# A change to a kernel

A Trainium2 kernel in raw Bass. Each change is traced through the code before it is run; then its result is given, and at the end why.

## The inputs

From the reference program:

~~~python
D_MODEL = 1024
BATCH = 1
SEQ = 256
DEPTH = 1
GRID_W = 64
CTX_LEN = 256
N_MOD = 6
NORM_EPS = 1e-6
MIX_WIDTH = D_MODEL
RET_HEADS = 4
RET_WIDTH = MIX_WIDTH // 2
RET_DV = RET_WIDTH // RET_HEADS
RET_DK = RET_DV // 2
RET_CHUNK = 128
DIFF_HEADS = 4
DIFF_WIDTH = MIX_WIDTH - RET_WIDTH
DIFF_DV = DIFF_WIDTH // DIFF_HEADS
DIFF_D = DIFF_DV // 2
Q_BLOCK = 128
ROPE_DIM = RET_DK
ROPE_BASE = 10000.0
RET_QK_COLS = RET_HEADS * RET_DK
IN_SPLITS = (RET_QK_COLS, 2 * RET_QK_COLS, 2 * RET_QK_COLS + RET_WIDTH, 2 * RET_QK_COLS + 2 * RET_WIDTH, 2 * RET_QK_COLS + 2 * RET_WIDTH + DIFF_WIDTH, 2 * RET_QK_COLS + 2 * RET_WIDTH + 2 * DIFF_WIDTH)
IN_COLS = 2 * RET_QK_COLS + 2 * RET_WIDTH + 3 * DIFF_WIDTH
PEER_HEADS = 8
PEER_NKEYS = 128
PEER_N_EXPERTS = PEER_NKEYS * PEER_NKEYS
PEER_QDIM = 256
PEER_HALF = PEER_QDIM // 2
PEER_TOPK = 16
PEER_BLOCK = 128
D_PLE = 256
D_MIX = 2 * D_MODEL
GM_WIDTH = D_MIX // 2
GM_HEADS = 8
GM_HEAD_DIM = GM_WIDTH // GM_HEADS
def setup_inputs(seed=0):
    out = dict(first_inputs(seed))
    for name, value in second_inputs(seed + 1).items():
        if name != "x":
            out[name + "_2"] = value
    return out
def setup_inputs(seed=0):
    import zlib
    import numpy as np
    out = dict(_drawn_inputs(seed))
    spreads = {}
    factors = {'norm1_g': 8.0,
     'norm2_g': 8.0,
     'ret_norm_g': 8.0,
     'diff_qk_norm_g': 8.0,
     'diff_lambda': 5.666,
     'diff_norm_g': 31.422,
     'peer_w_query': 3.233,
     'peer_sub_keys': 3.243,
     'peer_u': 3.617,
     'peer_v': 3.233,
     'gm_ln_g_2': 91.11,
     'gm_ln_b_2': 200.0,
     'conv_b_2': 29.878,
     'ple_norm_2': 200.0,
     'ple_b_gate_2': 200.0,
     'ffn1_norm_2': 8.0,
     'mix_norm_2': 4.573,
     'gm_b_s_2': 28.2,
     'gm_out_norm_2': 8.0,
     'dt_bias_2': 3.046,
     'a_log_2': 4.511,
     'd_skip_2': 52.971,
     'ssm_norm_2': 8.0,
     'ffn2_norm_2': 8.0,
     'p_2': 2.884,
     'ple_w_gate_2': 4.152,
     'ple_w_proj_2': 2.893}
    for name, (base, spread) in spreads.items():
        noise = np.random.default_rng([zlib.crc32(name.encode()), seed]).standard_normal(out[name].shape)
        drawn = base * np.exp(spread * noise) if base else spread * noise
        out[name] = __import__('jax').numpy.asarray(drawn.astype(out[name].dtype))
    for name, factor in factors.items():
        out[name] = (out[name] * factor).astype(out[name].dtype)
    return out
~~~

## The kernel

This version passes the check below. Parts that the changes do not touch are left out, as marked.

~~~python
from contextlib import ExitStack
import numpy as np
import concourse.bass as bass
from concourse import mybir
F32 = mybir.dt.float32
F32R = mybir.dt.float32r
BF16 = mybir.dt.bfloat16
U32 = mybir.dt.uint32
ALU = mybir.AluOpType
ACT = mybir.ActivationFunctionType
AXX = mybir.AxisListType.X
MUL, ADD, SUB, MAX, MIN, EQ = ALU.mult, ALU.add, ALU.subtract, ALU.max, ALU.min, ALU.is_equal
EPS = 1e-6
LAM_INIT = 0.8 - 0.6 * 1.0
NEG = -3.0e38
CH = 2048
NRAW = 4
HF = CH // 2
NH = 3
AHEAD = 2
NQ = 4
QI = 128 // NQ
# ... lines 23 to 36 left out
class Queue:
    def __init__(self, sem, serial):
        self.sem, self.serial, self.n, self.ops, self.seen = sem, serial, 0, [], {}
    def last(self):
        return (self.sem, self.n)
    def do(self, fn, after=(), alone=False):
        waits = []
        own = [self.last()] if self.serial and self.n and not alone else []
        for s, v in own + [t for t in after if t is not None]:
            if self.seen.get(s.name, 0) < v:
                self.seen[s.name] = v
                waits.append((s, v))
        self.n += 1
        self.ops.append((waits, fn, self.sem, 1))
        return (self.sem, self.n)
    def dma(self, sem, fn, after=()):
        self.ops.append((list(after), fn, sem, 16))
# ... lines 54 to 58 left out
def bc(ap, axis, n):
    a = ap.unsqueeze(axis)
    shape = list(a.shape)
    shape[axis] = n
    return a.broadcast_to(shape)
def program(nc, wall, cols_d, rows_d, bigrows_d, dist_d, x_d, ctx_d, pT_d, gws_d, out_d, n_chunks):
    with ExitStack() as es:
        def sb(name, *shape, dt=F32):
            return es.enter_context(nc.sbuf_tensor(name, [128, *shape], dt))
        def sem(name):
            return es.enter_context(nc.semaphore(name))
        V, A, P, T = (Queue(sem("s_v"), True), Queue(sem("s_a"), True), Queue(sem("s_p"), True),
                      Queue(sem("s_t"), False))
        def tt(out, a, b, op, after=(), q=V):
            return q.do(lambda e: e.tensor_tensor(out, a, b, op), after)
        def ts(out, a, s1, s2=None, op0=MUL, op1=None, after=(), q=V):
            if op1 is None:
                return q.do(lambda e: e.tensor_scalar(out, a, s1, None, op0), after)
            return q.do(lambda e: e.tensor_scalar(out, a, s1, s2, op0, op1), after)
        def stt(out, a, s, b, op0=MUL, op1=ADD, after=()):
            return V.do(lambda e: e.scalar_tensor_tensor(out, a, s, b, op0, op1), after)
        def cp(out, a, after=(), q=V):
            return q.do(lambda e: e.tensor_copy(out, a), after)
        def red(out, a, op=ADD, after=()):
            return V.do(lambda e: e.tensor_reduce(out, a, AXX, op), after)
        def rcp(out, a, after=()):
            return V.do(lambda e: e.reciprocal(out, a), after)
        def mset(ap, c, after=(), q=P):
            return q.do(lambda e: e.memset(ap, c), after)
        def act(out, a, func, scale=1.0, bias=None, acc=None, after=()):
            if bias is None:
                if acc is None:
                    return A.do(lambda e: e.activation(out, a, func, scale=scale), after)
                return A.do(lambda e: e.activation(out, a, func, scale=scale, accum_out=acc), after)
            if acc is None:
                return A.do(lambda e: e.activation(out, a, func, bias=bias, scale=scale), after)
            return A.do(lambda e: e.activation(out, a, func, bias=bias, scale=scale, accum_out=acc), after)
        def pe(mms, after=()):
            def go(e):
                for o, l, r, st, sp in mms:
                    last = e.matmul(o, l, r, start=st, stop=sp, skip_group_check=True)
                return last
            return T.do(go, after)
        def petr(trs, after=()):
# ... lines 103 to 107 left out
        PB = [es.enter_context(nc.psum_tensor(f"pb{i}", [128, 512], F32)) for i in range(8)]
# ... lines 109 to 111 left out
        HX = sb("HX", 2, 8, 256, dt=F32R)
        HC = sb("HC", 2, 8, 256, dt=F32R)
# ... lines 114 to 116 left out
        modT = sb("modT", 48, 2)
# ... lines 118 to 120 left out
        def col(name):
            return cols[:, COFF[name][0]:COFF[name][1]]
        def row(name):
            return rows[:, ROFF[name][0]:ROFF[name][1]]
        ident = col("ident")
# ... lines 126 to 128 left out
            def get(self, *shape, dt=None):
                n = 1
                for s in shape:
                    n *= s
                v = ar[:, self.at:self.at + n]
                self.at += n
                assert self.at <= AW, self.at
                if dt is not None:
                    v = v.bitcast(dt)
                if len(shape) == 2:
                    v = v.rearrange("p (a b) -> p a b", a=shape[0])
                if len(shape) == 3:
                    v = v.rearrange("p (a b c) -> p a b c", a=shape[0], b=shape[1])
                return v
# ... lines 143 to 151 left out
        IN, XIN = (s_in, 32), (s_x, 32)
        class Stream:
            n = made = 0
            ready, freed = {}, {}
            lo = V
        def split_next():
# ... lines 158 to 160 left out
            src = raw[:, n % NRAW, (u % 2) * HF:(u % 2 + 1) * HF]
            land = (s_raw[n % NRAW], 16 * (n // NRAW + 1))
            old = Stream.freed.get(u - NH)
            ta = act(w_hi[:, u % NH, :], src, ACT.Copy, after=[land, old])
# ... lines 165 to 176 left out
        def mm3(out, l, r, start, stop):
            return [(out, l[0], r[0], start, False), (out, l[0], r[1], False, False),
                    (out, l[1], r[0], False, stop)]
        def hi_lo(hi, lo, full, after):
            ta = act(hi, full, ACT.Copy, after=after)
            return tt(lo, full, hi.bitcast(F32), SUB, after=list(after) + [ta])
        def barrier():
            ends = [q.last() for q in (V, A, P, T) if q.n]
            return ends
        a1 = Arena()
        ctx = a1.get(2, 1024)
        scr = a1.get(1024)
        xn = a1.get(4, 1024)
# ... lines 190 to 195 left out
        kTr = a2.get(2, 512)
# ... lines 197 to 205 left out
        def pj(i, a, b):
            if i < 2:
                return pjx[:, i, a:b]
            o = CTX_AT[a // 512]
            return pjc[:, i - 2, a + o:b + o]
        lg = sm[:, 0:8]
        sa, sb_, sc, sd = sm[:, 8:24], sm[:, 24:40], sm[:, 40:56], sm[:, 56:57]
        lam = sm[:, 57:58]
        dma_early = []
        def softplus_neg(out, a, t1, t2, t3, sign, n_after=()):
# ... lines 216 to 218 left out
            ta = act(t1, t1, ACT.Exp, scale=-1.0, after=[tv])
            ts(t2, t1, 1.0, op0=ADD, after=[ta])
            tv = V.last()
            ta = act(t3, t2, ACT.Ln, after=[tv])
# ... lines 223 to 234 left out
        for h in range(4):
# ... lines 236 to 240 left out
            ta = act(mtmp[:, 1, :], dist[:, 3, :], ACT.Exp, scale=lb)
# ... lines 242 to 245 left out
        tv = red(sa[:, 0:2], mtmp[:, 0, 0:128].rearrange("p (a b) -> p a b", a=2))
        ta = act(sa[:, 0:2], sa[:, 0:2], ACT.Exp, after=[tv])
        tt(lam, sa[:, 0:1], sa[:, 1:2], SUB, after=[ta])
        t_lam = ts(lam, lam, LAM_INIT, op0=ADD)
        c2 = col("c2")
        mfree = [None] * 4
        ta = act(c2, c2, ACT.Silu, after=[IN])
        c4 = HX[:, :, :, :].rearrange("p a k t -> p (a k t)")[:, 0:1024].rearrange("p (k m) -> p k m", k=8)
        tz = V.do(lambda e: e.memset(HX[:, :, :, :].bitcast(F32).rearrange("p a k t -> p (a k t)")[:, 0:1024], 0.0))
        c2v = c2.rearrange("p (k j) -> p k j", j=2)
        t_c = hi_lo(c4[:, :, 0:2], c4[:, :, 2:4], c2v, [ta, tz])
        for g in range(12):
            for hh in range(4):
                w, rdy, u = half()
                wv = view(w, "p (k n) -> p k n", k=2)
                mms = []
                for kk in range(2):
                    for part in range(2):
                        mms.append((PB[g % 4][:, :], c4[:, 2 * hh + kk, :], wv[part][:, kk, :],
                                    hh == 0 and kk == 0 and part == 0, hh == 3 and kk == 1 and part == 1))
                Stream.freed[u] = tp = pe(mms, [rdy, t_c, mfree[g % 4]])
            mfree[g % 4] = act(mrow[0:4, g, :], PB[g % 4][0:4, :], ACT.Copy, after=[tp])
        pm = PB[4][:, 0:192].rearrange("p (n j) -> p n j", j=4)
        tp = petr([(pm[:, n, :], mrow[0:4, n // 4, (n % 4) * 128:(n % 4 + 1) * 128], ident[0:4, 0:4])
                   for n in range(48)], [A.last(), IN])
        for j in range(2):
# ... lines 272 to 314 stand in the diff
        for j in range(2):
            ts(G1[:, :, j], modT[:, 8:16, j], 1.0, op0=ADD)
# ... lines 317 to 327 stand in the diff
        def heads8(ap):
            return ap.rearrange("p (h d) -> p h d", d=64)
        w5 = xn[:, 0:2, :].rearrange("p a b -> p (a b)")
        s1, s2 = w5[:, 0:512], w5[:, 512:1024]
        r8 = sa[:, 0:8]
        def qk_norm(ap, g, after):
            tt(s1, ap, ap, MUL, after=after)
            red(r8, heads8(s1))
            tv = ts(r8, r8, 1.0 / 64, EPS, MUL, ADD)
            ta = act(r8, r8, ACT.Sqrt, after=[tv])
            tt(heads8(ap), heads8(ap), bc(qkg[:, g * 64:(g + 1) * 64], 1, 8), MUL)
            rcp(r8, r8, after=[ta])
            return tt(heads8(ap), heads8(ap), bc(r8, 2, 64), MUL)
        def rope(ap, i, after):
            cs = col("cos").rearrange("p (t d) -> p t d", t=2)[:, i, :]
            sn = col("sin").rearrange("p (t d) -> p t d", t=2)[:, i, :]
            tt(heads8(s1), heads8(ap), bc(cs, 1, 8), MUL, after=after)
# ... lines 345 to 347 left out
            for b in range(2):
                for a in range(2):
                    o_, x_, s_ = tv[:, :, a, b, :], xv[:, :, a, 1 - b, :], bc(sv[:, a, b, :], 1, 8)
                    V.do(lambda e, o_=o_, x_=x_, s_=s_: e.tensor_tensor(o_, x_, s_, MUL), alone=True)
            return tt(ap, s1, s2, ADD)
        def side1():
# ... lines 354 to 370 left out
            def gather_T(z, dst, srcs):
                b = 6 + z
                tp = petr([(PB[b][:, j * 128:(j + 1) * 128], s_, ident) for j, s_ in enumerate(srcs)],
                          t_qk + [fr[z]])
                fr[z] = act(dst, PB[b][:, 0:128 * len(srcs)], ACT.Copy, after=[tp])
            for m in range(2):
                gather_T(0, qTr[:, m, :], [pj(i, m * 128, (m + 1) * 128) for i in range(2)])
                gather_T(1, kTr[:, m, :], [pj(i, 256 + m * 128, 256 + (m + 1) * 128) for i in range(4)])
                yield
            for m in range(4):
                gather_T(0, qTd[:, m, :], [pj(i, 1536 + m * 128, 1664 + m * 128) for i in range(2)])
                gather_T(1, kTd[:, m, :], [pj(i, 2048 + m * 128, 2176 + m * 128) for i in range(4)])
                yield
        steps = side1()
        Stream.lo = P
        for pos_, g in enumerate([3, 4, 0, 1, 5, 2]):
            tiles = [0, 1] if g in (2, 3) else [0, 1, 2, 3]
            for hh in range(4):
                w, rdy, u = half()
                wv = view(w, "p (k n) -> p k n", k=2)
                mms = []
                for i in tiles:
                    c0 = 256 if (g == 0 and i >= 2) else 0
                    b = PB[4 * (pos_ % 2) + i]
                    src = HX if i < 2 else HC
                    i0 = (i % 2) * 128
                    for kk in range(2):
# ... lines 398 to 404 stand in the diff
                c0 = 256 if (g == 0 and i >= 2) else 0
                o, b = pj(i, g * 512 + c0, (g + 1) * 512), PB[4 * (pos_ % 2) + i][:, c0:512]
                bankfree[(pos_ % 2, i)] = act(o, b, ACT.Silu if g == 2 else ACT.Copy, after=[tp])
            t_grp[g] = [A.last()]
        for _ in steps:
            pass
        Stream.lo = V
        t_pj = [V.last(), A.last()]
        t_qT = [A.last()]
        PT = xn[:, 0:2, :]
        yv = xn[:, 2:4, :]
        free_y = None
        t_pt = [None, None]
        used = [None, None]
        for h in range(4):
            base, m = 64 * (h % 2), h // 2
            for jj in range(2):
                b = PB[2 + jj]
                mms = []
                for j in (2 * jj, 2 * jj + 1):
                    mms.append((b[:, (j % 2) * 256:(j % 2) * 256 + 256],
                                kTr[base:base + 64, m, j * 128:(j + 1) * 128], qTr[base:base + 64, m, :], True, True))
                tp = pe(mms, t_qT + [t_pt[jj]])
                t_pt[jj] = stt(PT[:, h % 2, jj * 512:(jj + 1) * 512], b[:, :], 0.125,
                               msk[:, h, jj * 512:(jj + 1) * 512], MUL, MUL, after=[tp, used[h % 2], A.last()])
            mms = []
            for i in range(2):
                for j in range(4):
                    mms.append((PB[4 + i][:, h * 128:(h + 1) * 128],
                                PT[:, h % 2, j * 256 + i * 128:j * 256 + i * 128 + 128],
                                pj(j, 512 + h * 128, 512 + (h + 1) * 128), j == 0, j == 3))
            used[h % 2] = pe(mms, [V.last()] + t_pj)
        t_y = T.last()
        for i in range(2):
            t_yf = cp(yv[:, i, 0:512], PB[4 + i][:, :], after=[t_y])
        E = [[pj(0, 0, 512), pj(1, 0, 512)], [pj(0, 1536, 2048), pj(1, 1536, 2048)]]
# ... lines 441 to 446 stand in the diff
        s_free = [t_pt[0], t_pt[0], t_pt[0], t_pt[1]]
        def scores(n):
            h, i, r = n // 2, n % 2, n % 2
            return [pe([(PB[2 * r + p][:, :], qTd[64 * p:64 * p + 64, h, i * 128:(i + 1) * 128],
                         kTd[64 * p:64 * p + 64, h, :], True, True)], t_qT + [s_free[2 * r + p]]) for p in range(2)]
        def exps(n, tps):
            r = n % 2
            for p in range(2):
                b = PB[2 * r + p]
                m_ = mx[:, 2 * r + p:2 * r + p + 1]
                red(m_, b[:, :], MAX, after=[tps[p]])
                tv = ts(m_, m_, -0.125)
                s_free[2 * r + p] = t_e[r] = act(E[r][p], b[:, :], ACT.Exp, scale=0.125, bias=m_,
                                                 acc=sums[:, 2 * r + p:2 * r + p + 1], after=[tv, t_y])
        def combine(n):
            r = n % 2
            r_ = rr[:, 2 * r:2 * r + 2]
            rcp(r_, sums[:, 2 * r:2 * r + 2], after=[t_e[r]])
            ts(r_[:, 1:2], r_[:, 1:2], lam, -1.0, MUL, MUL)
            ts(aa[r], E[r][0], r_[:, 0:1], after=[aa_used[r]])
            return stt(aa[r], E[r][1], r_[:, 1:2], aa[r])
        def turn_a(n, tv):
            r = n % 2
            b = PB[4 + r]
            aa_used[r] = tp = petr([(b[:, j * 128:(j + 1) * 128], aa[r][:, j * 128:(j + 1) * 128], ident)
                                    for j in range(4)], [tv, tr_free[r]])
            tr_free[r] = act(aT[r], b[:, :], ACT.Copy, after=[tp, aT_used[r]])
        def weigh(n):
            h, i, r = n // 2, n % 2, n % 2
            aT_used[r] = pe([(PB[6 + i][:, h * 128:(h + 1) * 128], aT[r][:, j * 128:(j + 1) * 128],
                              pj(j, 2560 + h * 128, 2560 + (h + 1) * 128), j == 0, j == 3) for j in range(4)],
                            [tr_free[r]])
        for n in range(2):
            exps(n, scores(n))
        for n in range(8):
            tv = combine(n)
            if n < 6:
                tps = scores(n + 2)
            turn_a(n, tv)
            if n:
# ... lines 487 to 513 stand in the diff
                for i in range(2):
# ... lines 515 to 543 stand in the diff
        a5.at = 8192
        skeep = a5.get(2048)
        qT = a5.get(16, 256)
        S = a5.get(16, 128)
        assert a5.at <= 16384
        xn3 = qT.rearrange("p a b -> p (a b)")[:, 0:2048].rearrange("p (a b) -> p a b", a=2)
        scr3 = qT.rearrange("p a b -> p (a b)")[:, 2048:3072]
# ... lines 551 to 563 left out
        gate5 = a3.get(1024)
# ... lines 565 to 569 left out
        wfull = a3.get(512)
        WR = HC[:, :, :, :].rearrange("p a k t -> p (a k t)")[:, 0:2048].rearrange("p (r s n) -> p r s n", r=2, s=2)
        assert a6.at <= past_choice
        one32 = a3.get(2048)
        oneB = one32.bitcast(BF16).rearrange("p (a b c) -> p a b c", a=2, b=TB)
# ... lines 575 to 607 stand in the diff
            Stream.freed[u] = tt(skeep[:, m * HF:(m + 1) * HF], w[0].bitcast(F32), w[1].bitcast(F32), ADD,
                                 after=[rdy])
        sk = skeep.rearrange("p (m n) -> p m n", m=16)
        i16 = col("iota")[:, 0:16]
        Ss = [S, one32.rearrange("p (a b) -> p a b", a=16)]
        t_ss = []
        for i in range(2):
            for q4 in range(4):
                tp = pe([(PB[q4][:, j * 128:(j + 1) * 128], qT[:, 4 * q4 + j, i * 128:(i + 1) * 128],
                          sk[:, 4 * q4 + j, :], True, True) for j in range(4)], t_q + [V.last(), A.last()])
                t_s = act(Ss[i][:, 4 * q4:4 * q4 + 4, :].rearrange("p a b -> p (a b)"), PB[q4][:, :], ACT.Copy,
                          after=[tp])
            t_ss.append(t_s)
        def top16(jobs, after):
            for half_ in range(2):
                c_ = slice(8 * half_, 8 * half_ + 8)
                for n_, (vals, idx, src) in enumerate(jobs):
                    V.do(lambda e, v_=vals[:, c_], s_=src: e.max(v_, s_), after, alone=n_ > 0)
                for n_, (vals, idx, src) in enumerate(jobs):
                    V.do(lambda e, v_=vals[:, c_], s_=src, i_=idx[:, c_]: e.max_index(i_, v_, s_), alone=n_ > 0)
                if half_ == 0:
                    for n_, (vals, idx, src) in enumerate(jobs):
                        V.do(lambda e, v_=vals[:, c_], s_=src: e.match_replace(s_, v_, s_, NEG), alone=n_ > 0)
# ... lines 631 to 638 left out
        for i in range(2):
            Stream.lo = P
            for c in range(8 * i, 8 * i + 8):
                ps, tp = u_mm(c)
# ... lines 643 to 654 left out
            ta = act(gsel, gsel, ACT.Exp, after=[tv])
# ... lines 656 to 658 left out
            for side in range(2):
# ... lines 660 to 666 left out
                for h in range(8):
                    o_ = oh[:, h, :].rearrange("p (a b) -> p a b", a=16)
                    V.do(lambda e, o_=o_, h=h: e.tensor_tensor(o_, bc(paf[:, h, :], 2, 16), bc(i16, 1, 16), EQ),
                         alone=h > 0)
                for h in range(8):
                    o_ = oh[:, h, :].rearrange("p (a b) -> p a b", a=16)
                    V.do(lambda e, o_=o_, h=h, side=side: e.tensor_tensor(o_, o_, bc(ixf[:, 2 * h + side, :], 1, 16), MUL),
                         alone=h > 0)
# ... lines 675 to 678 left out
        for i, (src, rdy) in enumerate([(selC, sel0), (sel, sel_ready)]):
# ... lines 680 to 692 left out
        def one_hots(q, b):
# ... lines 694 to 697 left out
            tb_ = V.do(lambda e: e.tensor_tensor(oneB[:, r], bc(iota, 1, TB), bc(selT[:, 1, t0:t1], 2, 128), EQ),
                       alone=True)
# ... lines 700 to 703 left out
        def g_block(q, b, t_one, dst_free):
            r = b % 2
            mms = [(PB[6 + r][:, j * QI:(j + 1) * QI], oneB[:, r, j, :], oneA[:, r, k, j, :], k == 0, k == 2)
# ... lines 707 to 717 left out
        def make_w(c, src, t_src):
            q, i1 = c // 16, (2 * c) % QI
            wv = wfull.rearrange("p (i t) -> p i t", i=2)
# ... lines 721 to 723 left out
        def v_part(c, tw):
            for m in range(2):
                w, rdy, u = half()
                mms = []
# ... lines 728 to 733 left out
                Stream.freed[u] = afree[c % 2] = pe(mms, [rdy, tw])
        tw = make_w(0, act0[:, 0, :], t_act0)
        made = {0: one_hots(1, 0)}
        for c in range(64):
# ... lines 738 to 740 left out
            ps = None
            if 16 <= c + 1 < 64:
                ps, tu = u_mm(c + 1)
# ... lines 744 to 747 left out
            if c < 63:
                if ps is None:
                    tw = make_w(c + 1, act0[:, c + 1, :], t_act0)
                else:
                    ufree[(c + 1) % 2] = act(actb[:, (c + 1) % 2, :], ps, ACT.Gelu,
                                             after=[tu, wdone.get(c - 1)])
                    tw = make_w(c + 1, actb[:, (c + 1) % 2, :], ufree[(c + 1) % 2])
        tp = T.last()
        for i in range(2):
# ... lines 757 to 765 stand in the diff
            sg = a.get(2, 512)
            mfull = a.get(512)
# ... lines 768 to 775 stand in the diff
            bfree = [None, None]
            def gu(c):
# ... lines 778 to 784 stand in the diff
                        tv = tt(mfull, sg[:, c % 2, :], PB[b][:, :], MUL, after=[ta, tp])
                        bfree[c % 2] = hi_lo(mid[:, c % 2, 0, :], mid[:, c % 2, 1, :], mfull, [tv, dfree[c % 2]])
                return bfree[c % 2]
            def down(c, tm):
                for m in range(2):
                    w, rdy, u = half()
                    mms = []
                    for i in range(2):
                        a_ = m * 256 + i * 128
                        for hf in range(2):
                            mms += mm3(PB[2 * i + hf][:, :], [mid[:, c % 2, s_, a_:a_ + 128] for s_ in range(2)],
                                       [v_[:, hf * 512:(hf + 1) * 512] for v_ in w], c == 0 and m == 0,
                                       c == 10 and m == 1)
                    Stream.freed[u] = dfree[c % 2] = pe(mms, [rdy, tm])
            tm = gu(0)
            for c in range(11):
                nx = gu(c + 1) if c < 10 else None
                down(c, tm)
                tm = nx
# ... lines 804 to 810 stand in the diff
        u = a.get(2, 1024)
        v = a.get(2, 1024)
        z = a.get(2, 1024)
        xbT = a.get(12, 260)
        cvT = a.get(12, 256)
        big = a.get(2048)
        gw = a.get(8, 128)
        xs = a.get(2, 1024)
# ... lines 819 to 831 left out
        xn_ = xs
        scr_ = y[:, 0, :]
        lnst = a.get(16)
        tmp = a.get(3, 32)
        BIG = (s_big, 16)
# ... lines 837 to 844 stand in the diff
        t_gw = P.do(lambda e: e.affine_select(out=gw, in_=gw, pattern=[[0, 8], [1, 128]], compare_op=ALU.is_ge,
                                              fill=0.0, base=0, channel_multiplier=-1), [(s_gw, 16)])
        dtw = col("dtw").rearrange("p (k n) -> p k n", k=8)
        dtp = HC[:, :, :, :].rearrange("p a k t -> p (a k t)")[:, 0:256].rearrange("p (s k n) -> p s k n", s=2, k=8)
        t_dw = hi_lo(dtp[:, 0], dtp[:, 1], dtw, bar)
# ... lines 850 to 856 stand in the diff
                mms += mm3(PB[6][:, i * 16:(i + 1) * 16], hl(k, i), [dtp[:, s_, k, :] for s_ in range(2)],
                           k == 0, k == 7)
        t_dt = pe(mms, t_h + [t_dw])
        t_ev = {}
        def side():
            for i in range(2):
                tt(dt[:, i, :], PB[6][:, i * 16:(i + 1) * 16], row("dtb"), ADD, after=[t_dt])
            dtf = dt.rearrange("p a b -> p (a b)")
            softplus_neg(tmp[:, 0, :], dtf, tmp[:, 1, :], tmp[:, 2, :], dta.rearrange("p a b -> p (a b)"), 1)
            cp(dtf, tmp[:, 0, :])
            ta = act(an, row("alog"), ACT.Exp)
            ts(an, an, -1.0, after=[ta])
            t_dta = tt(dta, dt, bc(an, 1, 2), MUL)
            tp = pe([(PB[7][:, i * 16:(i + 1) * 16], col("tri"), dta[:, i, :], True, True) for i in range(2)], [t_dta])
            yield
            cw = col("convw").rearrange("p (m k) -> p m k", k=4)
            cb_ = col("convb")
            for m in range(12):
                tv = ts(cvT[:, m, :], xbT[:, m, 4:260], cw[:, m, 3:4], cb_[:, m:m + 1], MUL, ADD, after=[t_zero])
                for k in range(3):
                    tv = stt(cvT[:, m, :], xbT[:, m, 1 + k:257 + k], cw[:, m, k:k + 1], cvT[:, m, :])
                t_cv = act(cvT[:, m, :], cvT[:, m, :], ACT.Silu, after=[tv])
                if m == 0:
                    tv = cp(acs, PB[7][:, 0:32].rearrange("p (a b) -> p a b", a=2), after=[tp])
# ... lines 881 to 886 left out
            free = {4: None, 5: None}
# ... lines 888 to 911 left out
            for i in range(2):
                tv = ts(v[:, i, :], v[:, i, :], lnst[:, i:i + 1], op0=SUB)
                ta = act(y[:, i, :], v[:, i, :], ACT.Square, acc=lnst[:, 2 + i:3 + i], after=[tv])
            yield
            tv = ts(lnst[:, 2:4], lnst[:, 2:4], 1.0 / 1024, EPS, MUL, ADD, after=[ta])
            ta = act(lnst[:, 2:4], lnst[:, 2:4], ACT.Sqrt, after=[tv])
# ... lines 918 to 938 left out
            for h in range(16):
# ... lines 940 to 949 left out
                if h % 8 == 7:
                    s_ = slice(g_ * 512, (g_ + 1) * 512)
# ... lines 952 to 965 left out
        steps = side()
        gfree_ = [None, None]
        for gi, (name, dst, f) in enumerate([("v", v, ACT.Gelu), ("v", v, ACT.Gelu), ("u", u, ACT.Gelu),
                                             ("u", u, ACT.Gelu), ("z", z, ACT.Silu), ("z", z, ACT.Silu)]):
            b0 = 2 * (gi % 2)
            for hh in range(4):
                w, rdy, uu = half()
                wv = view(w, "p (k n) -> p k n", k=2)
                mms = []
# ... lines 975 to 987 left out
        for _ in steps:
            pass
        Stream.lo = V
        for i in range(2):
            tt(y[:, i, :], y[:, i, :], z[:, i, :], MUL, after=[t_ev["z"]])
        tp = T.last()
        sq = xdt
        for i in range(2):
            act(sq[:, i, :], u[:, i, :], ACT.Square, acc=lnst[:, 4 + i:5 + i], after=[V.last(), tp])
            for g_ in range(2):
                act(sq[:, i, g_ * 512:(g_ + 1) * 512], y[:, i, g_ * 512:(g_ + 1) * 512], ACT.Square,
                    acc=lnst[:, 6 + 2 * i + g_:7 + 2 * i + g_])
        ts(lnst[:, 4:6], lnst[:, 4:6], 1.0 / 1024, EPS, MUL, ADD, after=[A.last()])
        tv = ts(lnst[:, 6:10], lnst[:, 6:10], 1.0 / 512, EPS, MUL, ADD)
        ta = act(lnst[:, 4:10], lnst[:, 4:10], ACT.Sqrt, after=[tv])
        rcp(lnst[:, 4:10], lnst[:, 4:10], after=[ta])
        for i in range(2):
            ts(u[:, i, :], u[:, i, :], lnst[:, 4 + i:5 + i])
            for g_ in range(2):
                s_ = slice(g_ * 512, (g_ + 1) * 512)
                ts(y[:, i, s_], y[:, i, s_], lnst[:, 6 + 2 * i + g_:7 + 2 * i + g_])
        catg = col("catg")
        cat = [HX, HC]
        def out_cat(k0):
            def go(k, ps, tp):
# ... lines 1013 to 1027 stand in the diff
        xn_ = a.get(2, 1024)
        scr_ = a.get(1024)
        gt = a.get(2, 1024)
        big2 = a.get(2048)
        pT = a.get(2, 256)
# ... lines 1033 to 1041 stand in the diff
                tt(gt[:, i, s_], PB[2 * i + hf][:, :], big2[:, s_], ADD, after=[tp, (s_big, 32)])
        act(gt, gt, ACT.Sigmoid, after=[V.last()])
        pf = pT.rearrange("p a b -> p (a b)")
        pr = HC[:, :, :, :].rearrange("p a k t -> p (a k t)")[:, 0:1024].rearrange("p (s k t) -> p s k t", s=2, k=2)
# ... lines 1046 to 1052 stand in the diff
                tt(gt[:, i, s_], gt[:, i, s_], PB[4 + 2 * i + hf][:, :], MUL, after=[tp, A.last()])
            tt(x[:, i, :], x[:, i, :], gt[:, i, :], ADD)
        for i in range(2):
            act(scr_, x[:, i, :], ACT.Square, acc=rs[:, i:i + 1], after=[V.last()])
        tv = ts(rs[:, 0:2], rs[:, 0:2], 1.0 / 1024, EPS, MUL, ADD, after=[A.last()])
        ta = act(rs[:, 0:2], rs[:, 0:2], ACT.Sqrt, after=[tv])
        rcp(rs[:, 0:2], rs[:, 0:2], after=[ta])
        for i in range(2):
            stt(gt[:, i, :], x[:, i, :], rs[:, i:i + 1], big2[:, 1024:2048], MUL, MUL)
        P.dma(s_out, lambda e: e.dma_start(out_d.rearrange("(i p) d -> p i d", p=128), gt), [V.last()])
        assert Stream.n == 2 * n_chunks, Stream.n
        block = es.enter_context(nc.Block())
        @block.sync
        def _(e):
# ... lines 1067 to 1069 left out
            for n in range(n_chunks):
                if n == 2:
                    e.dma_start(x[:, :, :], x_d.rearrange("(i p) d -> p i d", p=128)).then_inc(s_x, 16)
                    e.dma_start(ctx, ctx_d.rearrange("(i p) d -> p i d", p=128)).then_inc(s_x, 16)
                if n >= NRAW:
                    for s_, v_ in released[n - NRAW]:
                        e.wait_ge(s_, v_)
                e.dma_start(raw[:, n % NRAW, :], wall[n]).then_inc(s_raw[n % NRAW], 16)
        @block.tensor
        def _(e):
            T.run(e)
        @block.scalar
        def _(e):
            A.run(e)
        @block.vector
        def _(e):
            V.run(e)
        @block.gpsimd
        def _(e):
# ... lines 1089 to 1168 left out
~~~

## The check

Each version is built for the chip and then run in the instruction-level simulator with its race detector on. The run must end, and the outputs must be finite and agree with the reference within bounds. A version can fail by a data race, a semaphore race, a deadlock, NaN or inf, wrong values, a read of memory that it has not written, or a refusal by the build. The simulator fills memory that was never written with NaN and refuses most reads of bytes that still belong to an earlier tile.

## Change 1, to the kernel above

~~~diff
--- before.py
+++ after.py
@@ -272,43 +272,48 @@
             tt(modT[:, :, j], pm[:, :, j], col("bmod"), ADD, after=[tp])
             t_mod = tt(modT[:, :, j], modT[:, :, j], pm[:, :, 2 + j], ADD)
         rs = sm[:, 58:62]
-        def norm_T(srcs, after, gcols, scols, xn_, scr_, nf=1024, outs=None):
+        def norm_T(srcs, each, after, xn_, scr_, outs, nf=1024):
             nt = len(srcs)
             for i, s in enumerate(srcs):
-                ta = act(scr_, s, ACT.Square, acc=rs[:, i:i + 1], after=after)
+                ta = act(scr_, s, ACT.Square, acc=rs[:, i:i + 1], after=list(after) + [each[i]])
             tv = ts(rs[:, 0:nt], rs[:, 0:nt], 1.0 / nf, EPS, MUL, ADD, after=[ta])
             ta = act(rs[:, 0:nt], rs[:, 0:nt], ACT.Sqrt, after=[tv])
-            rcp(rs[:, 0:nt], rs[:, 0:nt], after=[ta])
+            tv = rcp(rs[:, 0:nt], rs[:, 0:nt], after=[ta])
+            t_xn = []
             for i, s in enumerate(srcs):
-                tv = ts(xn_[:, i, :], s, rs[:, i:i + 1])
-            turn(lambda i, k: xn_[:, i, k * 128:(k + 1) * 128], nt, 8, gcols, scols, outs, [tv])
-        def turn(src, nt, nk, gcols, scols, outs, after):
-            free = {}
-            for k in range(nk):
-                b = 4 + k % 4
+                if i % 2:
+                    t_xn.append(act(xn_[:, i, :], s, ACT.Copy, scale=rs[:, i:i + 1], after=[tv]))
+                else:
+                    t_xn.append(ts(xn_[:, i, :], s, rs[:, i:i + 1], after=after))
+            return turn(lambda i, k: xn_[:, i, k * 128:(k + 1) * 128], nt, range(8), outs, t_xn)
+        def turn(src, nt, ks, outs, after, banks=(4, 5, 6, 7)):
+            free, toks, pend = {}, [], []
+            for n, k in enumerate(ks):
+                b = banks[n % len(banks)]
                 tp = petr([(PB[b][:, i * 128:(i + 1) * 128], src(i, k), ident) for i in range(nt)],
                           list(after) + [free.get(b)])
                 w = 128 * nt
-                free[b] = outs(k, PB[b][:, 0:w], tp)
-        fsc = sb("fsc", 2, 256)
+                free[b], rest = outs(k, PB[b][:, 0:w], tp)
+                if pend:
+                    toks.append(pend.pop()())
+                pend.append(rest)
+            return toks + [pend.pop()()]
+        fsc = sb("fsc", 3, 256)
         class Fs:
             n = 0
-            used = [None, None]
         def split_out(ps, hi, lo, gain, shift, after):
-            r = Fs.n % 2
+            f = fsc[:, Fs.n % 3, :]
             Fs.n += 1
-            f = fsc[:, r, :]
             if shift is None:
                 tf = ts(f, ps, gain, after=after)
-            elif r:
-                tf = act(f, ps, ACT.Identity, scale=gain, bias=shift, after=list(after) + [Fs.used[r]])
             else:
                 tf = ts(f, ps, gain, shift, MUL, ADD, after=after)
-            Fs.used[r] = hi_lo(hi, lo, f, [tf])
-            return Fs.used[r]
-        def evac_h(gc, scx):
+            ta = act(hi, f, ACT.Copy, after=[tf])
+            return tf, lambda: V.do(lambda e: e.tensor_tensor(lo, f, hi.bitcast(F32), SUB), [tf, ta], alone=True)
+        def evac_h(gc, scx, after=()):
             def go(k, ps, tp):
-                return split_out(ps, HX[:, 0, k, :], HX[:, 1, k, :], gc(k), scx(k) if scx else None, [tp])
+                return split_out(ps, HX[:, 0, k, :], HX[:, 1, k, :], gc(k), scx(k) if scx else None,
+                                 [tp] + list(after))
             return go
         G1 = sc[:, 0:16].rearrange("p (k j) -> p k j", j=2)
         G2 = sa[:, 0:8]
@@ -317,11 +322,11 @@
             tt(G1[:, :, j], G1[:, :, j], col("n1"), MUL)
         t_g1 = V.last()
         def out1(k, ps, tp):
-            split_out(ps[:, 0:256], HX[:, 0, k, :], HX[:, 1, k, :], G1[:, k, 0:1], modT[:, k, 0:1],
-                      [tp, t_g1, t_mod])
+            _, fin = split_out(ps[:, 0:256], HX[:, 0, k, :], HX[:, 1, k, :], G1[:, k, 0:1], modT[:, k, 0:1],
+                               [tp, t_g1, t_mod])
+            fin()
             return split_out(ps[:, 256:512], HC[:, 0, k, :], HC[:, 1, k, :], G1[:, k, 1:2], modT[:, k, 1:2], [tp])
-        norm_T([x[:, 0, :], x[:, 1, :], ctx[:, 0, :], ctx[:, 1, :]], [XIN], None, None, xn, scr, outs=out1)
-        t_h = [V.last(), A.last()]
+        t_hk = norm_T([x[:, 0, :], x[:, 1, :], ctx[:, 0, :], ctx[:, 1, :]], [XIN] * 4, [], xn, scr, out1)
         bankfree = {}
         t_grp = {}
         qkg = row("qkg")
@@ -398,7 +403,8 @@
                         k = 2 * hh + kk
                         mms += mm3(b[:, c0:512], [src[:, s_, k, i0:i0 + 128] for s_ in range(2)],
                                    [v_[:, kk, c0:512] for v_ in wv], k == 0, k == 7)
-                Stream.freed[u] = tp = pe(mms, [rdy] + t_h + [bankfree.get((pos_ % 2, i)) for i in tiles])
+                Stream.freed[u] = tp = pe(mms, [rdy, t_hk[2 * hh + 1]] +
+                                          [bankfree.get((pos_ % 2, i)) for i in tiles])
                 if pos_:
                     next(steps, None)
             for i in tiles:
@@ -441,6 +447,12 @@
         aa = [pj(0, 2048, 2560), pj(1, 2048, 2560)]
         aT = [pj(2, 2048, 2560), pj(3, 2048, 2560)]
         mx, sums, rr = sa[:, 0:4], sa[:, 4:8], sa[:, 8:12]
+        r16 = sb_[:, 0:16]
+        ysq = kTr
+        mg = col("mixg")
+        t_mg = ts(mg[:, 4:8], mg[:, 4:8], 1.0 - LAM_INIT)
+        def heads4(ap):
+            return ap.rearrange("p (h d) -> p h d", d=128)
         t_e = [None, None]
         aa_used, aT_used, tr_free = [None, None], [None, None], [t_yf, t_yf]
         e_free = [None, None]
@@ -487,27 +499,38 @@
                 weigh(n - 1)
             if n < 6:
                 exps(n + 2, tps)
+            if n in (2, 3):
+                y_ = yv[:, n - 2, 0:512]
+                tt(ysq[:, n - 2, :], y_, y_, MUL, after=[t_y])
+                red(r16[:, 4 * n - 8:4 * n - 4], heads4(ysq[:, n - 2, :]))
+            if n == 6:
+                tv = ts(r16[:, 0:8], r16[:, 0:8], 1.0 / 128, EPS, MUL, ADD)
+                ta = act(r16[:, 0:8], r16[:, 0:8], ACT.Sqrt, after=[tv])
+                rcp(r16[:, 0:8], r16[:, 0:8], after=[ta])
+                for i in range(2):
+                    yh = heads4(yv[:, i, 0:512])
+                    tt(yh, yh, bc(r16[:, 4 * i:4 * i + 4], 2, 128), MUL)
+                    t_ret = tt(yv[:, i, 0:512], yv[:, i, 0:512], pj(i, 1024, 1536), MUL)
         weigh(7)
-        for i in range(2):
-            cp(yv[:, i, 512:1024], PB[6 + i][:, :], after=[T.last()])
-        ysq = pj(0, 0, 1024)
-        r16 = sa[:, 0:16]
-        for i in range(2):
-            tt(ysq, yv[:, i, :], yv[:, i, :], MUL)
-            red(r16[:, 8 * i:8 * i + 8], ysq.rearrange("p (h d) -> p h d", d=128))
-        tv = ts(r16, r16, 1.0 / 128, EPS, MUL, ADD)
-        ta = act(r16, r16, ACT.Sqrt, after=[tv])
-        rcp(r16, r16, after=[ta])
-        for i in range(2):
-            yh = yv[:, i, :].rearrange("p (h d) -> p h d", d=128)
-            tt(yh, yh, bc(r16[:, 8 * i:8 * i + 8], 2, 128), MUL)
-            tt(yv[:, i, 0:512], yv[:, i, 0:512], pj(i, 1024, 1536), MUL)
-        mg = col("mixg")
-        ts(mg[:, 4:8], mg[:, 4:8], 1.0 - LAM_INIT)
-        t_yn = [V.last(), T.last()]
-        turn(lambda i, k: yv[:, i, k * 128:(k + 1) * 128], 2, 8, None, None, evac_h(lambda k: mg[:, k:k + 1], None), t_yn)
-        t_h = [V.last(), A.last()]
-        def tok_major(nk, banks, lhs, after, per=2, first=True, last=True):
+        t_av = [aT_used[0], aT_used[1]]
+        t_cp = [act(yv[:, i, 512:1024], PB[6 + i][:, :], ACT.Copy, after=t_av) for i in range(2)]
+        def y_block(i, k):
+            return yv[:, i, k * 128:(k + 1) * 128]
+        out3 = evac_h(lambda k: mg[:, k:k + 1], None, [t_mg])
+        t_hk = turn(y_block, 2, range(4), out3, [t_ret] + tr_free, banks=(4, 5))
+        for i in range(2):
+            y_ = yv[:, i, 512:1024]
+            tt(ysq[:, i, :], y_, y_, MUL, after=[t_cp[i]])
+            red(r16[:, 8 + 4 * i:12 + 4 * i], heads4(ysq[:, i, :]))
+        tv = ts(r16[:, 8:16], r16[:, 8:16], 1.0 / 128, EPS, MUL, ADD)
+        ta = act(r16[:, 8:16], r16[:, 8:16], ACT.Sqrt, after=[tv])
+        rcp(r16[:, 8:16], r16[:, 8:16], after=[ta])
+        for i in range(2):
+            yh = heads4(yv[:, i, 512:1024])
+            tv = tt(yh, yh, bc(r16[:, 8 + 4 * i:12 + 4 * i], 2, 128), MUL)
+        t_hk += turn(y_block, 2, range(4, 8), out3, [tv] + t_hk + t_cp, banks=(6, 7, 4, 5))
+        t_s = list(s_free)
+        def tok_major(nk, banks, lhs, t_k, after=(), steps=None):
             for k in range(nk):
                 w, rdy, u = half()
                 mms = []
@@ -515,29 +538,38 @@
                     for hf in range(2):
                         mms += mm3(PB[banks[2 * i + hf]][:, :], lhs(k, i), [v_[:, hf * 512:(hf + 1) * 512] for v_ in w],
                                    k == 0, k == nk - 1)
-                Stream.freed[u] = pe(mms, [rdy] + list(after))
+                Stream.freed[u] = pe(mms, [rdy, t_k[k]] + list(after))
+                if steps is not None:
+                    for _ in range(2):
+                        next(steps, None)
             return T.last()
         def hl(k, i):
             return [HX[:, s_, k, i * 128:(i + 1) * 128] for s_ in range(2)]
-        def row_of(colap, dst, dg, banks):
+        def row_of(colap, dst, dg, banks, after):
+            used_ = [None, None]
             for k in range(8):
-                tv = ts(dg[:, k % 2, :], ident, colap(k), after=[T.last()])
-                tp = pe([(PB[banks[k // 4]][:, (k % 4) * 128:(k % 4 + 1) * 128], ones, dg[:, k % 2, :], True, True)],
-                        [tv, t_ones, A.last()])
+                tv = ts(dg[:, k % 2, :], ident, colap(k), after=[used_[k % 2]])
+                yield
+                used_[k % 2] = tp = pe([(PB[banks[k // 4]][:, (k % 4) * 128:(k % 4 + 1) * 128], ones, dg[:, k % 2, :],
+                                         True, True)], [tv] + after)
             for b in range(2):
                 cp(dst[:, b * 512:(b + 1) * 512], PB[banks[b]][:, :], after=[tp])
         gate = pjx[:, 0, 2048:3072]
         ones = pj(0, 1024, 1152)
         dg = pj(1, 1152, 1408).rearrange("p (a b) -> p a b", a=2)
-        t_ones = mset(ones, 1.0, after=t_yn)
-        row_of(lambda k: modT[:, 16 + k, 0:1], gate, dg, [4, 5])
-        tp = tok_major(8, [0, 1, 2, 3], hl, t_h)
+        t_ones = mset(ones, 1.0, after=[t_ret])
+        steps = row_of(lambda k: modT[:, 16 + k, 0:1], gate, dg, [4, 5], [t_ones] + t_hk)
+        tp = tok_major(8, [0, 1, 2, 3], hl, t_hk, t_s, steps)
+        for _ in steps:
+            pass
         yo = pj(1, 0, 512)
+        t_x = []
         for i in range(2):
             for hf in range(2):
                 tt(yo, PB[2 * i + hf][:, :], gate[:, hf * 512:(hf + 1) * 512], MUL, after=[tp])
-                tt(x[:, i, hf * 512:(hf + 1) * 512], x[:, i, hf * 512:(hf + 1) * 512], yo, ADD)
-        bar = barrier()
+                tv = tt(x[:, i, hf * 512:(hf + 1) * 512], x[:, i, hf * 512:(hf + 1) * 512], yo, ADD)
+            t_x.append(tv)
+        bar = [A.last(), P.last(), T.last()]
         a3 = Arena()
         G = a3.get(2, 256, QI)
         a5 = Arena()
@@ -575,33 +607,44 @@
         ts(G2, modT[:, 32:40, 0], 1.0, op0=ADD, after=bar)
         tt(G2, G2, col("n2"), MUL)
         t_g2 = V.last()
-        out2 = evac_h(lambda k: G2[:, k:k + 1], lambda k: modT[:, 24 + k, 0:1])
-        norm_T([x[:, 0, :], x[:, 1, :]], bar + [t_g2], None, None, xn3, scr3, outs=out2)
-        t_h = [V.last(), A.last()]
+        out2 = evac_h(lambda k: G2[:, k:k + 1], lambda k: modT[:, 24 + k, 0:1], [t_g2])
+        t_hk = norm_T([x[:, 0, :], x[:, 1, :]], t_x, bar, xn3, scr3, out2)
+        t_h = t_hk
         ones = G[:, 0, 0:4, :].rearrange("p a b -> p (a b)")
         dg = G[:, 0, 8:16, :].rearrange("p a b -> p (a b)").rearrange("p (a b) -> p a b", a=2)
-        t_ones = mset(ones, 1.0, after=bar)
-        row_of(lambda k: modT[:, 40 + k, 0:1], gate5, dg, [4, 5])
-        t_row = [V.last()]
-        def feat_major(nchunks, dst, after, banks, evac):
+        t_ones = mset(ones, 1.0, after=bar + [t_x[1]])
+        steps = row_of(lambda k: modT[:, 40 + k, 0:1], gate5, dg, [4, 5], [t_ones] + t_h)
+        def feat_major(nchunks, t_k, banks, evac, steps=None):
             free = {}
             for c in range(nchunks):
                 b = banks[c % len(banks)]
                 for m in range(2):
-                    tp = feat_half(PB[b][:, m * 256:(m + 1) * 256], list(after) + [free.get(b)])
+                    tp = feat_half(PB[b][:, m * 256:(m + 1) * 256], [free.get(b)], t_k if c == m == 0 else None)
                 free[b] = evac(c, PB[b][:, :], tp)
-        def feat_half(out, after):
+                if steps is not None:
+                    for _ in range(2):
+                        next(steps, None)
+        def feat_half(out, after, t_k=None):
             w, rdy, u = half()
             wv = view(w, "p (k n) -> p k n", k=8)
             mms = []
             for k in range(8):
-                mms += mm3(out, [v_[:, k, :] for v_ in wv], [HX[:, s_, k, :] for s_ in range(2)], k == 0, k == 7)
-            Stream.freed[u] = tp = pe(mms, [rdy] + list(after))
+                m_ = mm3(out, [v_[:, k, :] for v_ in wv], [HX[:, s_, k, :] for s_ in range(2)], k == 0, k == 7)
+                if t_k is None:
+                    mms += m_
+                else:
+                    tp = pe(m_, [rdy, t_k[k]] + list(after))
+            if t_k is None:
+                tp = pe(mms, [rdy] + list(after))
+            Stream.freed[u] = tp
             return tp
         def ev_q(c, ps, tp):
             o = qT[:, 2 * c:2 * c + 2, :].rearrange("p a b -> p (a b)")
             return act(o, ps, ACT.Copy, after=[tp]) if c % 2 else cp(o, ps, after=[tp])
-        feat_major(8, None, t_h + t_row, [6, 7], ev_q)
+        feat_major(8, t_h, [6, 7], ev_q, steps)
+        for _ in steps:
+            pass
+        t_row = [V.last()]
         t_q = [V.last(), A.last()]
         for m in range(2):
             w, rdy, u = half()
@@ -757,9 +800,9 @@
             for hf in range(2):
                 yo = actb[:, 0, :]
                 tt(yo, PB[2 * i + hf][:, :], gate5[:, hf * 512:(hf + 1) * 512], MUL, after=[tp])
-                tt(x[:, i, hf * 512:(hf + 1) * 512], x[:, i, hf * 512:(hf + 1) * 512], yo, ADD)
+                t_x[i] = tt(x[:, i, hf * 512:(hf + 1) * 512], x[:, i, hf * 512:(hf + 1) * 512], yo, ADD)
         def ffn(gname):
-            bar = barrier()
+            bar = [A.last(), P.last(), T.last()]
             a = Arena()
             xn_ = a.get(2, 1024)
             scr_ = a.get(1024)
@@ -768,8 +811,7 @@
             mid = HC[:, :, :, :].rearrange("p a k t -> p (a k t)")[:, 0:2048].rearrange(
                 "p (r s n) -> p r s n", r=2, s=2)
             g = col(gname)
-            norm_T([x[:, 0, :], x[:, 1, :]], bar, None, None, xn_, scr_, outs=evac_h(lambda k: g[:, k:k + 1], None))
-            t_h = [V.last(), A.last()]
+            t_k = norm_T([x[:, 0, :], x[:, 1, :]], t_x, bar, xn_, scr_, evac_h(lambda k: g[:, k:k + 1], None))
             gfree_, ufree_, dfree = None, None, [None, None]
             prev = None
             bk = [(4, 5), (6, 7)]
@@ -778,7 +820,8 @@
                 for part in range(2):
                     b = bk[c % 2][part]
                     for m in range(2):
-                        tp = feat_half(PB[b][:, m * 256:(m + 1) * 256], t_h + [bfree[c % 2]])
+                        tp = feat_half(PB[b][:, m * 256:(m + 1) * 256], [bfree[c % 2]] if c > 1 else t_k[-4:],
+                                       t_k if c == part == m == 0 else None)
                     if part == 0:
                         ta = act(sg[:, c % 2, :], PB[b][:, :], ACT.Silu, after=[tp, bfree[c % 2]])
                     else:
@@ -804,7 +847,7 @@
             for i in range(2):
                 for hf in range(2):
                     xs = x[:, i, hf * 512:(hf + 1) * 512]
-                    stt(xs, PB[2 * i + hf][:, :], 0.5, xs, MUL, ADD, after=[T.last()])
+                    t_x[i] = stt(xs, PB[2 * i + hf][:, :], 0.5, xs, MUL, ADD, after=[T.last()])
         ffn("f1")
         bar = barrier()
         a = Arena()
@@ -837,8 +880,8 @@
         P.dma(s_big, lambda e: e.dma_start(big[:, 0:2048], bigrows_d[0:2048].partition_broadcast(128)), bar)
         P.dma(s_gw, lambda e: e.dma_start(gw, gws_d.rearrange("p (h t) -> p h t", h=8)), bar)
         g = col("mixn")
-        norm_T([x[:, 0, :], x[:, 1, :]], bar, None, None, xn_, scr_, outs=evac_h(lambda k: g[:, k:k + 1], None))
-        t_h = [V.last(), A.last()]
+        t_hk = norm_T([x[:, 0, :], x[:, 1, :]], t_x, bar, xn_, scr_, evac_h(lambda k: g[:, k:k + 1], None))
+        t_h = t_hk
         Stream.lo = P
         mset(xbT[:, :, 0:4], 0.0, after=bar)
         t_zero = P.last()
@@ -850,7 +893,7 @@
         def ev_xb(c, ps, tp):
             o = xbT[:, 2 * c:2 * c + 2, 4:260]
             return cp(o, ps.rearrange("p (a b) -> p a b", a=2), after=[tp])
-        feat_major(6, None, t_h, [4, 5], ev_xb)
+        feat_major(6, t_h, [4, 5], ev_xb)
         mms = []
         for i in range(2):
             for k in range(8):
@@ -1013,15 +1056,14 @@
                 H_ = cat[k0 // 8]
                 return split_out(ps, H_[:, 0, k, :], H_[:, 1, k, :], catg[:, k0 + k:k0 + k + 1], None, [tp])
             return go
-        turn(lambda i, k: u[:, i, k * 128:(k + 1) * 128], 2, 8, None, None, out_cat(0), [V.last()])
-        turn(lambda i, k: y[:, i, k * 128:(k + 1) * 128], 2, 8, None, None, out_cat(8), [V.last(), A.last()])
-        t_cat = [V.last(), A.last()]
+        t_hk = turn(lambda i, k: u[:, i, k * 128:(k + 1) * 128], 2, range(8), out_cat(0), [V.last(), tp])
+        t_hk += turn(lambda i, k: y[:, i, k * 128:(k + 1) * 128], 2, range(8), out_cat(8), [V.last(), A.last()])
         tp = tok_major(16, [0, 1, 2, 3], lambda k, i: [cat[k // 8][:, s_, k % 8, i * 128:(i + 1) * 128] for s_ in range(2)],
-                       t_cat)
+                       t_hk, [gfree_[0], gfree_[1]])
         for i in range(2):
             for hf in range(2):
                 xx = x[:, i, hf * 512:(hf + 1) * 512]
-                tt(xx, PB[2 * i + hf][:, :], xx, ADD, after=[tp])
+                t_x[i] = tt(xx, PB[2 * i + hf][:, :], xx, ADD, after=[tp])
         ffn("f2")
         bar = barrier()
         a = Arena()
@@ -1033,9 +1075,9 @@
         g = col("plen")
         P.dma(s_big, lambda e: e.dma_start(big2, bigrows_d[2048:4096].partition_broadcast(128)), bar)
         P.dma(s_pt, lambda e: e.dma_start(pT, pT_d.rearrange("p (k t) -> p k t", k=2)), bar)
-        norm_T([x[:, 0, :], x[:, 1, :]], bar, None, None, xn_, scr_, outs=evac_h(lambda k: g[:, k:k + 1], None))
-        t_h = [V.last(), A.last()]
-        tp = tok_major(8, [0, 1, 2, 3], hl, t_h)
+        t_hk = norm_T([x[:, 0, :], x[:, 1, :]], t_x, bar, xn_, scr_, evac_h(lambda k: g[:, k:k + 1], None))
+        t_h = t_hk
+        tp = tok_major(8, [0, 1, 2, 3], hl, t_h, bar)
         for i in range(2):
             for hf in range(2):
                 s_ = slice(hf * 512, (hf + 1) * 512)
@@ -1046,7 +1088,7 @@
         t_p = hi_lo(pr[:, 0].rearrange("p k t -> p (k t)"), pr[:, 1].rearrange("p k t -> p (k t)"), pf,
                     [(s_pt, 16)] + bar)
         tp = tok_major(2, [4, 5, 6, 7], lambda k, i: [pr[:, s_, k, i * 128:(i + 1) * 128] for s_ in range(2)],
-                       t_h + [t_p])
+                       [t_p] * 2, t_h)
         for i in range(2):
             for hf in range(2):
                 s_ = slice(hf * 512, (hf + 1) * 512)
~~~

### Trace

1. Hunks in order.
 - `norm_T`/`turn`/`split_out`: `turn` returns per-block tokens. The `lo` subtraction is deferred by one block, `fsc` grows from 2 to 3 slots, and the odd `xn_` row moves to A. Banks 4-7, HX and HC are touched.
 - `out1` and the projection: HX/HC, with a wait on `t_hk[2*hh+1]`.
 - Differential loop: `ysq = kTr`, `r16 = sb_`, and retention normalisation at n = 2, 3, 6.
 - After `weigh(7)`: A copies banks 6 and 7; two `turn` calls use banks (4,5) and (6,7,4,5).
 - `tok_major`, `row_of`: per-block waits; `row_of` becomes a generator on banks 4, 5.
 - `bar` drops V, and `t_x` is added.
 - `feat_major`/`feat_half`: the first half waits block by block; banks [6,7] and, later, [4,5].
 - `ffn`: `t_k[-4:]` is passed while c ≤ 1.
 - Mixer, concatenation and final projection: the same tokens.

2. Do three `fsc` slots suffice? In `turn` the V order is tf0, tf1, fin0, tf2, fin1, tf3, fin2. tf3 reuses slot 0; fin0 carries `[tf, ta]`, so A's read of slot 0 ended before fin0, and V is a serial queue. `out1` makes two splits per block: split 0, fin 0, split 1; split 2, fin 2, split 3 (slot 0), fin 1; split 4 (slot 1) after fin 1. Three slots are enough.

3. Does `alone=True` on fin lose an order? It skips only the wait on the preceding tf. It reads its own `f` with `tf` and `ta` named. The next serial V operation waits for the full count, which all earlier increments must have reached.

4. Are HX blocks overwritten while PE still reads them? A's `act(hi, f, ...)` follows tf, which follows the transposes' `tp`. PE matmuls complete in program order per the Trainium skill's TensorE page, so earlier readers of HX have finished. Closed by `tp`.

5. Does `bar` without V expose arena bytes? A's first Square waits `bar` and `t_x[0]`, a late V token. In `ffn` the scratch lies at columns 2048-3071, inside the former `G` (2·256·32 = 16384 columns), whose V readers precede `t_x[0]`. V's own `ts` into `xn_` is serial. A's odd `xn_` row waits for `rcp` on V. `rs` is likewise rewritten only after `t_x[0]`, later than V's last read of it.

6. Differential section. At n = 2, `tt(ysq...)` waits `t_y = T.last()`, taken after all retention matmuls, so `kTr` has no later reader. `y_` was copied by V. Before the first `turn`, `tr_free` covers A's reads of banks 4 and 5. The second `turn` waits `t_cp` for banks 6 and 7 and the first `t_hk` for banks 4 and 5. The copies wait both `aT_used` tokens, the second of which is `weigh(7)`. `tok_major` on banks 0-3 receives `t_s`, the last score activations, which follow V's `red`. `t_ones` waits `t_ret`, V's last read of `pj(0, 1024, 1536)`. The section closes.

7. Projection. Position 0 writes banks 0 and 1, which `turn` does not use. Position 1 writes banks 4-7, but PE has by then passed hh = 3 of position 0, which waits `t_hk[7]`; that token follows every tf. Closed.

8. `feat_major(8, t_h, [6, 7], ev_q, steps)`. For c = 0, m = 0 the call passes `[free.get(b)]` = `[None]` and `t_k`. The k = 0 matmuls go out by `pe(m_, [rdy, t_k[k]] + list(after))`, so their waits are `rdy` and `t_k[0]`, and the output is `PB[6][:, 0:256]`. Who last read bank 6? In `norm_T`, `turn` runs k = 0..7 with banks 4,5,6,7,4,5,6,7. Block 6 sits in bank 6, columns 0-255 (nt = 2), and is read by V's tf6.

9. Does anything order tf6 before that matmul? `t_k[0]` is fin0, placed on V after tf1 and before tf2. PE order helps only through waits already met: transpose 7 waits `free[7]` = tf3, transpose 6 waits `free[6]` = tf2. So on passing transpose 7, PE knows tf0..tf3 and then fin0. tf4, fin3, tf5, fin4, tf6 may all lie ahead. The first token implying tf6 is fin5, that is `t_k[5]`, and the k = 5 matmuls come after k = 0..4 have written the bank.

10. Could `rdy` supply the order? It comes from `half()`, and the body of the splitting code is partly left out. The printed constants are `AHEAD = 2`, `NH = 3`, and a split of u waits `freed[u - NH]`. Splitting ahead means that the half used first here was prepared during the preceding `tok_major`, before this norm's V work. In that case `rdy` says nothing of tf6. Were the split instead emitted inside this very call with `lo` on V, serial V would cover it; the constant speaks against that.

11. Does `row_of` close it? Its matmuls wait `[t_ones] + t_h`, but they touch banks 4 and 5 and are issued by `next(steps, None)` after chunk 0's matmuls. They come too late.

12. The mixer repeats the shape: `feat_major(6, t_h, [4, 5], ev_xb)` writes `PB[4][:, 0:256]` at k = 0 after `t_k[0]`. Bank 4's last reader is tf4. PE has seen tf3 and fin0; tf4 is implied only by fin3 = `t_k[3]`. Same opening.

13. `ffn`, by contrast: for c ≤ 1 it passes `t_k[-4:]`, so even the first matmul waits fin4..fin7, which cover every V read of banks 4-7. That path is closed. The final `tok_major` on banks 0-3 avoids the turn's banks; its second call on banks 4-7 takes `t_h`. The concatenation uses banks 0-3 with `gfree_`.

14. What would the collision do? PE starts a group with `start=True` in columns 0-255 of bank 6 while V may be reading the same columns. The Trainium skill's PSUM page says a TensorE write and a VectorE access on one bank and quadrant at once is a collision that hardware does not arbitrate, and that PSUM must be guarded by semaphore per bank. Here the bytes themselves overlap, so even byte-level tracking meets an unordered pair.

15. Weighing. The slots, arenas, HX reuse and differential reordering close. The first fault met is the second norm's block-6 evacuation against the first query matmul in bank 6; the mixer's bank 4 follows. The missing order does not depend on data, so a race report is the forecast. The remaining doubt is the unprinted part of `half()`.

Verdict before the run: it fails with a data race (chance of passing: 14 in 100).

### Result

The version failed with a data race.

~~~text
PsumBankConflict: PSUM bank conflict (core 0): DVE READ(pb6) and the earlier PE WRITE(pb6) both use PSUM bank 6, partitions 0-31, and nothing orders them: the earlier instruction is PE instruction #1067 and engine DVE is only synchronized with PE instructions through #1050.
Prior Instruction I-2114 :  PE Matmult out=[dt.float32@pb6_set:[[512, 128], [1, 256]]] in=[dt.float32r@HX_set+1024:[[4096, 128], [1, 256]], dt.float32r@w_lo_set+2560:[[3072, 128], [1, 128]]] start_tensor_calc=False stop_tensor_calc=False tile_size=(128, 128) tile_position=(0, 0)  update:S[s_t]++1
Current Instruction I-18910 : DVE TensorScalarPtr wait:S[s_t]>=168 out=[dt.float32@fsc_set:[[768, 128], [1, 256]]] in=[dt.float32@pb6_set:[[512, 128], [1, 256]], dt.float32@sm_set+14:[[64, 128], [1, 1]], dt.float32@modT_set+60:[[96, 128], [1, 1]]] op0=AluOpType.mult reverse0=False op1=AluOpType.add reverse1=False apply_transpose=False is_tensor_scalar_addr=False is_scalar_tensor_tensor=False is_tensor_tensor_scan=False negate_second_output=False  update:S[s_v]++1
~~~

## Trying a fix

Steps 8 and 9 found this fault. PE #1067 is a k = 4 matmul into `pb6` (HX offset 1024 = 4·256). The DVE read is tf6 (`modT` offset 60 = 2·30, `sm` offset 14). A repair must make PE wait for `t_k[b - 1]`; the shared `feat_major` line also mends step 12.

~~~diff
--- before.py
+++ after.py
@@ -620,5 +620,6 @@
                 b = banks[c % len(banks)]
                 for m in range(2):
-                    tp = feat_half(PB[b][:, m * 256:(m + 1) * 256], [free.get(b)], t_k if c == m == 0 else None)
+                    tp = feat_half(PB[b][:, m * 256:(m + 1) * 256], [free.get(b), t_k[b - 1]],
+                                   t_k if c == m == 0 else None)
                 free[b] = evac(c, PB[b][:, :], tp)
                 if steps is not None:
~~~

In `turn`, block b is the last user of bank b and fin(b-1) follows its evacuation on V. The first matmul into bank 6 now waits `t_k[5]`, and into bank 4 `t_k[3]`. Every token precedes its consumer, so no wait cycle arises, and no space is added. Later banks are covered too. The remaining risk is a second unordered pair in the mixer or concatenation, where several lines are unprinted. Chance of passing: 83 in 100.

The patched version passed the check.

The run confirms that the patched version passes with the added wait; it was not run on a chip. The patch cures the fault with the earliest `lo` token after each bank's last evacuation. It gives up overlap: the query matmuls of k = 0 to 4 now await `t_k[5]`. "must make PE wait" is too strong: banks 0 and 1, last read before `t_x[1]`, would also serve the query. No run tested the mixer's wait alone.

## Why change 1 failed

A per-block token guards what that block produced; a consumer that writes a PSUM bank also needs that bank's last evacuation. The gap comes from `turn`, where the token of block k is issued on V after the evacuations of the blocks up to k + 1 and before that of block k + 2. Before the change, `t_h + t_row` held V's last token. A chip could be harmed: the k = 0 matmul can overwrite block 6 in the same columns, and the Trainium skill's PSUM page says such collisions are not arbitrated.

The trace in hindsight. The forecast was right. Steps 8 and 9 decided it and hold. The message names a later matmul inside the window that step 9 describes, where step 15 named the first.

Two details of the trace are false, and neither changes its verdict. Step 3 says that `alone=True` skips only the wait on the preceding tf. The last fin of a `turn` call directly follows the fin before it, so there the skipped wait is the one on that fin. Step 6 calls `t_ret` V's last read of `pj(0, 1024, 1536)`. That token belongs to the i = 1 operation, which reads `pj(1, 1024, 1536)` and follows the i = 0 read on V.

Step 10 rested on the left-out part of `half()` and on the constant `AHEAD = 2`. The result settles that doubt, because nothing ordered the pair.

Step 12's second opening was never reported, since the message names bank 6. By the printed code it stands: nothing printed orders the k = 0 matmul into bank 4 after tf4, though its `rdy` comes from lines that are left out. The patched version closes it with the same line.

To carry over. When one wait on the last token is replaced by a wait per block, check for each PSUM bank the consumer writes that its first write there is ordered, by that block's token or by some other wait, after the last evacuation of that bank, and not only after the production of that block's operand.
